# A change to a kernel

A Trainium2 kernel in raw Bass. Each change is traced through the code before it is run; then its result is given, and at the end why.

## The inputs

From the reference program:

~~~python
D_MODEL = 1024
BATCH = 1
SEQ = 1024
DEPTH = 1
CHUNK = 64
A_HEADS = 8
A_KV_HEADS = 2
A_HEAD_DIM = 64
A_GROUP = A_HEADS // A_KV_HEADS
A_WINDOW = 128
A_WIN_CHUNKS = A_WINDOW // CHUNK
A_KEYS = A_WIN_CHUNKS * CHUNK
B_HEADS = 4
B_HEAD_DIM = 128
CONV_WIDTH = 4
PEER_HEADS = 8
N_KEYS = 128
N_EXPERTS = N_KEYS * N_KEYS
PEER_QUERY_DIM = 256
PEER_TOPK = 16
PEER_TOKEN_BLOCK = 128
LN_EPS = 1e-5
NORM_EPS = 1e-6
DN_ALPHA = (2 * DEPTH) ** 0.25
DN_BETA = (8 * DEPTH) ** -0.25
A_Q_W = A_HEADS * A_HEAD_DIM
A_KV_W = A_KV_HEADS * A_HEAD_DIM
B_W = B_HEADS * B_HEAD_DIM
MIX_WIDTH = A_Q_W + B_W
IN_WIDTHS = (A_Q_W, A_KV_W, A_KV_W, 3 * B_W, B_W, B_HEADS, B_HEADS)
IN_PROJ_W = sum(IN_WIDTHS)
IN_SPLITS = tuple(int(s) for s in np.cumsum(IN_WIDTHS)[:-1])
kernel_name = 'hybrid_swa_gdn_peer_deepnorm'
_drawn_inputs = setup_inputs
def setup_inputs(seed: int = 0) -> dict:
    key = jax.random.key(seed)
    ks = jax.random.split(key, 20)
    f32 = jnp.float32
    L = DEPTH
    nrm = jax.random.normal
    x = nrm(ks[0], (BATCH, SEQ, D_MODEL), f32)
    ln_in_g = 1.0 + 0.02 * nrm(ks[1], (D_MODEL,), f32)
    ln_in_b = 0.02 * nrm(ks[2], (D_MODEL,), f32)
    col_scale = np.concatenate([np.ones(A_Q_W + A_KV_W), np.full(A_KV_W, DN_BETA),
                                np.ones(2 * B_W), np.full(B_W, DN_BETA),
                                np.ones(B_W + 2 * B_HEADS)]).astype(np.float32)
    w_in = nrm(ks[3], (L, D_MODEL, IN_PROJ_W), f32) * (D_MODEL ** -0.5) * jnp.asarray(col_scale)
    conv_w = nrm(ks[4], (L, CONV_WIDTH, 3 * B_W), f32) * (CONV_WIDTH ** -0.5)
    a_sinks = nrm(ks[5], (L, A_HEADS), f32)
    b_a_log = jnp.log(jax.random.uniform(ks[6], (L, B_HEADS), f32, minval=1.0, maxval=16.0))
    dt = jnp.exp(jax.random.uniform(ks[7], (L, B_HEADS), f32, minval=math.log(1e-3), maxval=math.log(1e-1)))
    b_dt_bias = dt + jnp.log(-jnp.expm1(-dt))
    b_norm_w = 1.0 + 0.02 * nrm(ks[8], (L, B_HEAD_DIM), f32)
    w_out = nrm(ks[9], (L, MIX_WIDTH, D_MODEL), f32) * (MIX_WIDTH ** -0.5) * DN_BETA
    ln1_g = 1.0 + 0.02 * nrm(ks[10], (L, D_MODEL), f32)
    ln1_b = 0.02 * nrm(ks[11], (L, D_MODEL), f32)
    w_query = nrm(ks[12], (L, D_MODEL, PEER_HEADS * PEER_QUERY_DIM), f32) * (D_MODEL ** -0.5)
    sub_keys = nrm(ks[13], (L, PEER_HEADS, 2, N_KEYS, PEER_QUERY_DIM // 2), f32) * ((PEER_QUERY_DIM // 2) ** -0.5)
    expert_u = nrm(ks[14], (L, N_EXPERTS, D_MODEL), f32) * (D_MODEL ** -0.5)
    expert_v = nrm(ks[15], (L, N_EXPERTS, D_MODEL), f32) * DN_BETA
    ln2_g = 1.0 + 0.02 * nrm(ks[16], (L, D_MODEL), f32)
    ln2_b = 0.02 * nrm(ks[17], (L, D_MODEL), f32)
    return {'x': x, 'ln_in_g': ln_in_g, 'ln_in_b': ln_in_b, 'w_in': w_in, 'conv_w': conv_w,
            'a_sinks': a_sinks, 'b_a_log': b_a_log, 'b_dt_bias': b_dt_bias, 'b_norm_w': b_norm_w,
            'w_out': w_out, 'ln1_g': ln1_g, 'ln1_b': ln1_b, 'w_query': w_query, 'sub_keys': sub_keys,
            'expert_u': expert_u, 'expert_v': expert_v, 'ln2_g': ln2_g, 'ln2_b': ln2_b}
def setup_inputs(seed=0):
    import zlib
    import numpy as np
    out = dict(_drawn_inputs(seed))
    spreads = {}
    factors = {'a_sinks': 4.608, 'b_norm_w': 3.216, 'ln2_g': 2.858, 'ln2_b': 2.874}
    for name, (base, spread) in spreads.items():
        noise = np.random.default_rng([zlib.crc32(name.encode()), seed]).standard_normal(out[name].shape)
        drawn = base * np.exp(spread * noise) if base else spread * noise
        out[name] = __import__('jax').numpy.asarray(drawn.astype(out[name].dtype))
    for name, factor in factors.items():
        out[name] = (out[name] * factor).astype(out[name].dtype)
    return out
~~~

## The kernel

This version passes the check below. Parts that the changes do not touch are left out, as marked.

~~~python
import concourse.bass as bass
from concourse import mybir
from collections import namedtuple
from contextlib import ExitStack
import numpy as np
P = 128
S = 1024
D = 1024
T = S // P
KD = D // P
CHUNK = 64
AH, AKV, AD = 8, 2, 64
BH, BD = 4, 128
TAPS = 4
PH, NK, TOPK = 8, 128, 16
SLOTS = PH * TOPK
NCQ = AH * AD // P
NCONV = 3 * BH
NZ = BH
IN_W = 2824
AV, CONV0, Z0 = NCQ, NCQ + 1, NCQ + 1 + NCONV
NPROJ = Z0 + NZ
# ... lines 23 to 28 left out
NV = 8
# ... lines 30 to 37 left out
VECTOR_AT = [0, 2, 4, 6, 9, 11, 13, 15, 17, 19, 21, 23, 25, 26, 28, 30, 32, 33, 35, 36, 38, 40, 42] + list(range(43, 51)) + [
# ... lines 39 to 45 left out
    at = {n: half + half % 2 for n, half in vector.items() if n < 23}
# ... lines 47 to 51 left out
EARLY_MIX_PE = phase(range(12), [64, 64, 74, 76, 80, 82, 84, 86, 88, 90, 92, 94])
LATE_MIX = phase(list(range(12, 23)) + list(range(31, 37)),
                 [1, 2, 3, 4, 5, 6, 6, 7, 8, 10, 12, 18, 19, 20, 21, 22, 24])
LATE_MIX_PE = tensor_phase(LATE_MIX, **route_phase(13, 2), n35=25)
NEXT_MIX = phase(list(range(23)) + list(range(31, 37)),
                 [25, 26, 28, 29, 30, 32, 33, 34, 36, 37, 38, 40, 41, 42, 44, 45, 46, 48, 48, 50, 52, 54, 55,
                  62, 63, 63, 63, 63, 63])
NEXT_MIX_PE = tensor_phase(NEXT_MIX, **route_phase(57, 2))
FIRST_TAIL = phase(range(37, 50), [27, 28, 31, 35, 37, 39, 42, 44, 47, 49, 52, 60, 63])
FIRST_TAIL_PE = {48: 60, 49: 63}
MIX = phase(list(range(23)) + list(range(31, 37)),
            [7, 9, 11, 13, 15, 17, 19, 21, 23, 25, 27, 29, 31, 33, 35, 36, 37, 39, 39, 41, 43, 45, 47,
             55, 57, 59, 60, 62, 63])
MIX_PE = tensor_phase(MIX, **route_phase(49, 1))
TAIL = phase(range(37, 50), [1, 3, 10, 14, 18, 20, 22, 26, 28, 30, 32, 50, 52])
TAIL_PE = {48: 51, 49: 54}
SUM_AT, ROWS_AT = 4, 6
# ... lines 69 to 85 stand in the diff
NORM_EPS = 1e-6
ALPHA = 2.0 ** 0.25
NEG = -1.0e30
FAR = 1.0e30
CONST_COLS = {}
_at = 0
for _name, _n in (("ident", P), ("upto", P), ("after", P), ("decay_mask", P), ("ones", 1), ("chunk_of", 2),
                  ("level", 6 * P), ("ident_a", P), ("dist", 192), ("iota50", 50), ("iota_first", NFIRST)):
    CONST_COLS[_name] = (_at, _at + _n)
    _at += _n
NCONST = _at
def pieces(table, half):
    halves = table if isinstance(table, dict) else dict(enumerate(table))
    return [n for n in sorted(halves) if halves[n] == half]
def ring_of(t, i):
    return LAST_RING[i] if isinstance(t, int) and t >= T - 3 else MIXED_RING[i]
def units_beside(n):
    if n < 0:
        return range(NCHUNK, NCHUNK + AHEAD)
    first = NCHUNK + AHEAD + sum(BESIDE[:n])
    return range(first, first + BESIDE[n])
def constant_table():
    t = np.zeros((P, NCONST), np.float32)
    def put(name, a):
        lo, hi = CONST_COLS[name]
        t[:, lo:hi] = a.reshape(a.shape[0], -1)
# ... lines 112 to 137 left out
def build(nc, consts, x, ln_in_g, ln_in_b, w_in, conv_w, a_sinks, b_a_log, b_dt_bias, b_norm_w, w_out,
# ... lines 139 to 142 left out
    with ctx:
        def sb(name, shape, dt=fp32, c=ctx):
            return c.enter_context(nc.sbuf_tensor(name, shape, dt))
# ... lines 146 to 148 left out
        s_dve = sem("s_dve")
        s_act = sem("s_act")
        s_pool = sem("s_pool")
        C = sb("C", [P, NCONST])
        def const(name):
            lo, hi = CONST_COLS[name]
            return C[:, lo:hi]
        ident = const("ident")
        banks = [ctx.enter_context(nc.psum_tensor(f"bank{i}", [P, 1024], fp32)) for i in range(4)]
        proj_dram = nc.dram_tensor("proj_dram", (P, NPROJ, S), fp32).ap()
        h_dram = nc.dram_tensor("h_dram", (T, P, D), fp32).ap()
        ak_dram = nc.dram_tensor("ak_dram", (P, CHUNK + S), fp32).ap()
        gates = sb("gates", [P, 2, T, BH])
        keys_dram = nc.dram_tensor("keys_dram", (P, 2 * PH * NK), fp32).ap()
        wq = sb("wq", [P, KD, 2 * PH * P])
        s_wq = sem("s_wq")
        U = sb("U", [P, NU, D])
        V = sb("V", [P, NV, D])
        ZH = sb("ZH", [P, 32 * NSTEP + NSTEP - 1 + D])
        Zb, hx = ZH[:, 0:32 * NSTEP + NSTEP - 1], ZH[:, 32 * NSTEP + NSTEP - 1:]
        z_columns = ZH[:, NSTEP - 1:NSTEP - 1 + 32 * NSTEP].rearrange("p (b s j c) -> p b s j c", b=2, s=4, j=4)
        turned_keys = ZH[:, 0:2 * PH * NK].rearrange("p (i n) -> p i n", n=NK)
        raw_keys = U[:, 6:8, :].rearrange("p a (i n) -> p (a i) n", n=P)
        wbuf = U[:, 0:4, :].rearrange("p b (k n) -> p b k n", n=P)
        ybuf = U[:, 4, 0:768].rearrange("p (b n) -> p b n", b=2)
# ... lines 174 to 181 stand in the diff
        p_tap0 = [sem(f"p_tap0{u}") for u in range(2)]
        p_conv = [sem(f"p_conv{u}") for u in range(2)]
        p_stored = [sem(f"p_stored{u}") for u in range(2)]
        s_keys = sem("s_keys")
        s_keys_ps = sem("s_keys_ps")
        XB = 4
        s_small = sem("s_small")
        s_tr_free = [sem(f"s_tr_free{u}") for u in range(2)]
        a = ExitStack()
        scope[0] = a
        bc = sb("bc", [P, 2 * D], c=a)
        xin = sb("xin", [P, XB, D], c=a)
        nhalf = sb("nhalf", [P, 8], c=a)
        zpad = sb("zpad", [P, CHUNK], c=a)
        nl = sb("nl", [P, T * BH], c=a)[:, :]
        st = sb("st", [P, XB, 18], c=a)
        wab = sb("wab", [P, KD, 8], c=a)
        abT = sb("abT", [8, S], c=a)
        cwr = sb("cwr", [TAPS * NCONV + 1, P], c=a)
        hb = sb("hb", [P, 2, BH], c=a)
        gt = sb("gt", [P, 6, T * BH], c=a)
# ... lines 203 to 222 left out
        NTAP = TAPS * NCONV
        w_in_v = w_in[0].rearrange("(k p) e -> p k e", p=P)
        x_v = x[0].rearrange("(t p) d -> t p d", p=P)
        unit_ps = [banks[3][:, 0:512], banks[3][:, 512:1024]]
        def before(v):
            c, p = UNITS[v][1:]
            return TAPS - 1 if c in CONVS and p else 0
        def columns_of(c):
            if c < NCQ:
                return [(64 * half, w_in_v[:, :, 64 * c + 256 * half:64 * c + 256 * half + 64]) for half in range(2)]
            return [(0, w_in_v[:, :, P * c:P * c + P])]
        def load_weights(act, load):
            for at, src in columns_of(LOADS[load]):
                act.dma_start(wbuf[:, load % 4, :, at:at + src.shape[2]], src).then_inc(p_w[load % 4], 16)
        def pe_unit(pe, v):
            load, c, p = UNITS[v]
            lo, n = PARTS[p]
            past = before(v)
            if p < 2:
                pe.wait_ge(p_w[load % 4], 16 * len(columns_of(c)))
                pe.sem_inc(p_w[load % 4], -16 * len(columns_of(c)))
            pe.wait_ge(p_psfree[v % 2], 1)
            pe.sem_inc(p_psfree[v % 2], -1)
            for k in range(KD):
                last = nc.tensor.matmul(unit_ps[v % 2][:, 0:past + n], wbuf[:, load % 4, k, :], hT[:, k, lo - past:lo + n],
                                        start=k == 0, stop=k == KD - 1)
            last.then_inc(p_ps[v % 2], 1)
        def act_store(act, v):
            c, p = UNITS[v][1:]
            lo, n = PARTS[p]
            act.wait_ge(s_act, 1)
            act.sem_inc(s_act, -1)
            dst = ak_dram[:, CHUNK + lo:CHUNK + lo + n] if c == NCQ else proj_dram[:, c - (c > NCQ), lo:lo + n]
            act.dma_start(dst, obuf[:, v % 2, 0:n]).then_inc(p_stored[v % 2], 16)
        def act_first(act, v):
            load, c, p = UNITS[v]
            n, past = PARTS[p][1], before(v)
# ... lines 260 to 262 left out
            if (p != 1 or c in LATE) and load + 4 < len(LOADS):
                load_weights(act, load + 4)
            if c in CONVS:
                i = c - CONVS[0] + (TAPS - 1) * NCONV
                nc.scalar.activation(ybuf[:, u, 0:n], unit_ps[u][:, past:past + n], ACT.Copy,
                                     scale=cw[:, i:i + 1]).then_inc(p_tap0[u], 1)
                return
            act.wait_ge(p_stored[u], 16)
            act.sem_inc(p_stored[u], -16)
            if c < CONVS[0]:
                nc.scalar.copy(obuf[:, u, 0:n], unit_ps[u][:, 0:n]).then_inc(s_act, 1)
            else:
                nc.scalar.activation(ybuf[:, u, 0:n], unit_ps[u][:, 0:n], ACT.Silu).then_inc(s_act, 1)
                act.wait_ge(s_act, 1)
                act.sem_inc(s_act, -1)
                nc.scalar.activation(obuf[:, u, 0:n], ybuf[:, u, 0:n], ACT.Copy, scale=cw[:, NTAP:NTAP + 1]).then_inc(s_act, 1)
            act_store(act, v)
            act.sem_inc(p_psfree[u], 1)
        def act_second(act, v):
            c, p = UNITS[v][1:]
            u = v % 2
            if c not in CONVS:
                return
            act.wait_ge(p_conv[u], 1)
            act.sem_inc(p_conv[u], -1)
            act.wait_ge(p_stored[u], 16)
            act.sem_inc(p_stored[u], -16)
            nc.scalar.activation(obuf[:, u, 0:PARTS[p][1]], ybuf[:, u, 0:PARTS[p][1]], ACT.Silu).then_inc(s_act, 1)
            act_store(act, v)
        def dve_unit(dve, v):
            c, p = UNITS[v][1:]
            n, past = PARTS[p][1], before(v)
            u = v % 2
            if c not in CONVS:
                return
            dve.wait_ge(p_tap0[u], 1)
            dve.sem_inc(p_tap0[u], -1)
            for back in range(1, TAPS):
                i = c - CONVS[0] + (TAPS - 1 - back) * NCONV
                y = ybuf[:, u, 0:n] if past else ybuf[:, u, back:n]
                ps = unit_ps[u][:, past - back:past - back + n] if past else unit_ps[u][:, 0:n - back]
                nc.vector.scalar_tensor_tensor(y, ps, cw[:, i:i + 1], y, ALU.mult, ALU.add).then_inc(s_dve, 1)
                dve.wait_ge(s_dve, 1)
# ... lines 306 to 333 stand in the diff
            if c < CONVS[0]:
                nc.scalar.copy(late_obuf[u], ps).then_inc(s_act, 1)
            else:
                nc.scalar.activation(late_obuf[u], ps, ACT.Silu).then_inc(s_act, 1)
                act.wait_ge(s_act, 1)
                act.sem_inc(s_act, -1)
                nc.scalar.activation(late_obuf[u], late_obuf[u], ACT.Copy, scale=norm_w).then_inc(s_act, 1)
            act.wait_ge(s_act, 1)
# ... lines 342 to 348 stand in the diff
                def load_rows(i):
                    u = i % XB
                    if i >= XB:
                        sp.wait_ge(s_x_free[u], 1)
                        sp.sem_inc(s_x_free[u], -1)
                        sp.wait_ge(s_h_out[u], 16)
                        sp.sem_inc(s_h_out[u], -16)
                    sp.dma_start(xin[:, u, :], x_v[i]).then_inc(s_x[u], 16)
                load_rows(0)
                sp.dma_start(bc[:, 0:D], ln_in_g.partition_broadcast(P)).then_inc(s_small, 16)
                sp.dma_start(bc[:, D:2 * D], ln_in_b.partition_broadcast(P)).then_inc(s_small, 16)
                load_rows(1)
                sp.dma_start(C[:, :], consts).then_inc(s_const, 16)
                load_rows(2)
                sp.dma_start(cwr[0:NTAP, :], conv_w[0].rearrange("t (c p) -> (t c) p", p=P)).then_inc(s_small, 16)
                sp.dma_start(cwr[NTAP:NTAP + 1, :], b_norm_w).then_inc(s_small, 16)
# ... lines 365 to 390 left out
            def _(dve):
                def tile_statistics(u):
# ... lines 393 to 402 left out
                    nc.vector.tensor_scalar(st[:, u, 14:15], st[:, u, 13:14], LN_EPS, None, ALU.add).then_inc(s_root_in, 1)
                def tile_factor(u):
                    dve.wait_ge(s_root, 1)
                    dve.sem_inc(s_root, -1)
                    nc.vector.tensor_scalar(st[:, u, 15:16], st[:, u, 12:13], st[:, u, 14:15], -1.0,
                                            ALU.mult, ALU.mult).then_inc(s_stats[u], 1)
                def tile_affine(u):
                    dve.wait_ge(s_norm[u], 1)
                    dve.sem_inc(s_norm[u], -1)
                    nc.vector.tensor_tensor(xin[:, u, :], xin[:, u, :], bc[:, 0:D], ALU.mult).then_inc(s_dve, 1)
                    dve.wait_ge(s_dve, 1)
                    dve.sem_inc(s_dve, -1)
                    nc.vector.tensor_tensor(xin[:, u, :], xin[:, u, :], bc[:, D:2 * D], ALU.add).then_inc(s_dve, 1)
# ... lines 416 to 421 left out
                for i in range(T):
# ... lines 423 to 427 left out
                    if i == 0:
                        dve.wait_ge(s_cw, 1)
                        dve.sem_inc(s_cw, -1)
                        dve.sem_inc(p_psfree[0], 1)
                        dve.sem_inc(p_psfree[1], 1)
# ... lines 433 to 436 left out
                nc.vector.tensor_tensor(g4(0), tok[:, :, 0, :], hb[:, 0, :].unsqueeze(1).to_broadcast([P, T, BH]),
                                        ALU.add).then_inc(s_dve, 1)
                dve.wait_ge(s_dve, 1)
                dve.sem_inc(s_dve, -1)
                nc.vector.scalar_tensor_tensor(gt[:, 1, :], gt[:, 0, :], -1.0, gt[:, 0, :], ALU.mult, ALU.min).then_inc(s_dve, 1)
# ... lines 442 to 453 left out
                nc.vector.tensor_tensor(gt[:, 4, :], gt[:, 4, :], gt[:, 5, :], ALU.add).then_inc(s_dve, 1)
# ... lines 455 to 459 left out
                nc.vector.tensor_tensor(nl, nl, gt[:, 5, :], ALU.add).then_inc(s_dve, 1)
                dve.wait_ge(s_dve, 1)
                dve.sem_inc(s_dve, -1)
                nc.vector.tensor_tensor(nl, nl, gt[:, 4, :], ALU.mult).then_inc(s_dve, 1)
                dve.wait_ge(s_dve, 1)
                dve.sem_inc(s_dve, -1)
                nc.vector.tensor_tensor(nl, nl, gt[:, 1, :], ALU.mult).then_inc(s_dve, 1)
                dve.wait_ge(s_dve, 1)
                dve.sem_inc(s_dve, -1)
                nc.vector.scalar_tensor_tensor(gt[:, 0, :], gt[:, 0, :], 0.0, nl, ALU.max, ALU.add).then_inc(s_dve, 1)
                dve.wait_ge(s_dve, 1)
                dve.sem_inc(s_dve, -1)
                nc.vector.tensor_scalar(hb[:, 1, :], hb[:, 1, :], -1.0, None, ALU.mult).then_inc(s_dve, 1)
                dve.wait_ge(s_dve, 1)
                dve.sem_inc(s_dve, -1)
                nc.vector.tensor_tensor(gates[:, 0, :, :], g4(0), hb[:, 1, :].unsqueeze(1).to_broadcast([P, T, BH]),
                                        ALU.mult).then_inc(s_dve, 1)
                dve.wait_ge(s_dve, 1)
                dve.sem_inc(s_dve, -1)
                nc.vector.tensor_scalar(gt[:, 2, :], gt[:, 2, :], 1.0, None, ALU.add).then_inc(s_dve, 1)
# ... lines 480 to 484 left out
                for v in range(NCHUNK):
                    dve_unit(dve, v)
            @block.tensor
            def _(pe):
# ... lines 489 to 491 left out
                nc.tensor.transpose(banks[3][:, 512:512 + NTAP + 1], cwr[:, :], ident[0:NTAP + 1, 0:NTAP + 1]).then_inc(s_cw_ps, 1)
# ... lines 493 to 506 left out
                for half in range(2):
                    for k in range(KD):
                        last = nc.tensor.matmul(banks[2][0:8, 512 * half:512 * half + 512], wab[:, k, :],
                                                hT[:, k, 512 * half:512 * half + 512], start=k == 0, stop=k == KD - 1)
# ... lines 511 to 524 left out
                for v in range(T - 2, NCHUNK):
                    pe_unit(pe, v)
            @block.scalar
            def _(act):
                for u in range(2):
                    act.sem_inc(p_stored[u], 16)
# ... lines 531 to 534 left out
                nc.scalar.copy(cw, banks[3][:, 512:512 + NTAP + 1]).then_inc(s_cw, 1)
                def normalize(u):
                    act.wait_ge(s_stats[u], 1)
                    act.sem_inc(s_stats[u], -1)
                    nc.scalar.activation(xin[:, u, :], xin[:, u, :], ACT.Identity, bias=st[:, u, 15:16],
                                         scale=st[:, u, 14:15]).then_inc(s_norm[u], 1)
                def keep(i):
# ... lines 542 to 545 left out
                    nc.scalar.copy(hT[:, :, i * P:(i + 1) * P],
# ... lines 547 to 564 left out
                nc.scalar.copy(abT[:, :], banks[2][0:8, :]).then_inc(s_abT, 1)
# ... lines 566 to 568 left out
                nc.scalar.activation(gt[:, 2, :], gt[:, 2, :], ACT.Exp, scale=-1.0).then_inc(s_act, 1)
# ... lines 570 to 572 left out
                nc.scalar.activation(gt[:, 3, :], gt[:, 1, :], ACT.Copy, bias=1.0).then_inc(s_act, 1)
# ... lines 574 to 582 left out
                for half in range(2):
                    act.wait_ge(s_keys_ps, 1)
                    act.sem_inc(s_keys_ps, -1)
                    nc.scalar.copy(turned_keys[:, 8 * half:8 * half + 8, :].rearrange("p a n -> p (a n)"),
# ... lines 587 to 589 left out
                for v in range(T - 2, NCHUNK):
                    act_first(act, v)
                    act_second(act, v - 1)
                act_second(act, NCHUNK - 1)
                for u in range(2):
                    act.wait_ge(p_stored[u], 16)
# ... lines 596 to 600 left out
        arena = sb("arena", [P, ARENA], c=b)
# ... lines 602 to 643 left out
                return turned_keys[:, hp, :]
            return keys_part[0][:, hp, :] if hp < 12 else keys_part[1][:, hp - 12, :]
        raw = sb("raw", [P, NPROJ, P], c=b)
        X, XT, Pm = (raw[:, CONV0 + 4 * i:CONV0 + 4 * i + 4, :] for i in range(3))
        zt = raw[:, Z0:Z0 + NZ, :]
        akt = sb("akt", [P, CHUNK + P], c=b)
        vtok = sb("vtok", [P, 2, P], c=b)
        sml = sb("sml", [P, 64], c=b)
        att = sb("att", [P, 32], c=b)
        St = sb("St", [P, BH, P], c=b)
        pre = sb("pre", [P, D], c=b)
        pr = pre[:, :].rearrange("p (h n) -> p h n", n=256)
        sc = pr[:, :, CHUNK:CHUNK + 192]
        prT = pre[:, :].rearrange("p (i n) -> p i n", n=P)
        h1n = sb("h1n", [P, D], c=b)
        h1c = sb("h1c", [P, D], c=b)
# ... lines 660 to 665 stand in the diff
        egate = sb("egate", [P, SLOTS], c=b)
        eidx = sb("eidx", [P, 2, SLOTS], u32, c=b)
        eidxT = sb("eidxT", [P, 2, P], u32, c=b)
        dots = sb("dots", [P, 2, SLOTS], c=b)
        actT = sb("actT", [P, P], c=b)
        gl = actT
        v_rows = [V[:, 0:4, :], V[:, 4:8, :], view(0, 4, D), view(4 * D, 4, D)]
        norm_w = dots[:, 1, 0:1]
        st2 = stb
        b0 = banks[0]
        g = [banks[1][:, 0:512], banks[1][:, 512:1024], banks[2][:, 0:512], banks[2][:, 512:1024]]
        acc_ps = banks[3]
        heads = lambda a: a.rearrange("p (h n) -> p h n", h=BH)
        flat = lambda a: a.rearrange("p a n -> p (a n)")
        SS, RS, EG = sml[:, 0:8], sml[:, 8:16], sml[:, 16:32]
        CO = sml[:, 32:52].rearrange("p (c h) -> p c h", h=BH)
        NG4, SO = sml[:, 52:56], sml[:, 56:60]
        e_gc, e_rest, e_last = EG[:, 0:4], EG[:, 4:8], EG[:, 8:16]
        MX, SE, DEN, RD = att[:, 0:8], att[:, 8:16], att[:, 16:24], att[:, 24:32]
# ... lines 685 to 792 left out
        def bc3(a, n=P):
            return a.unsqueeze(2).to_broadcast([a.shape[0], a.shape[1], n])
# ... lines 795 to 816 left out
        with nc.Block() as block:
            @block.sync
            def _(sp):
# ... lines 820 to 827 left out
                def loads(t):
                    sp.wait_ge(b_raw_free, 1)
                    sp.sem_inc(b_raw_free, -1)
                    sp.dma_start(raw[:, :, :], proj_dram[:, :, bass.ts(t, P)]).then_inc(b_raw, 16)
# ... lines 832 to 876 left out
            def _(pool):
# ... lines 878 to 891 left out
                def v_wide(e, c):
                    ring = c // 4 % 4
                    token = c % 4 * NSTEP + c // 4
                    index = rows(ap=eidxT[:, e, token:token + 1], axis=0)
                    if ring < 2:
# ... lines 897 to 899 left out
                        pool.indirect_dma_start(V[:, c % 16, :], None, expert_v[0], index).then_inc(g_v[c % 16 // 2], 16)
                    else:
# ... lines 902 to 904 left out
                        pool.indirect_dma_start(U[:, c % 16 - 8, :], None, expert_v[0], index).then_inc(g_u[c % 16 - 8], 16)
# ... lines 906 to 948 left out
            def _(pe):
# ... lines 950 to 969 left out
                def scores(hh):
                    lo = 64 * hh
                    for i in range(4):
                        last = nc.tensor.matmul(b0[:, 256 * i:256 * i + 192], raw[lo:lo + 64, i, :], akt[lo:lo + 64, :],
# ... lines 974 to 989 left out
                def chunk_values(c):
                    lo = 64 * c
                    for h in range(BH):
                        last = nc.tensor.matmul(g[2][lo:lo + 64, h * P:(h + 1) * P], wk[:, BH + h, lo:lo + 64], St[:, h, :],
                                                start=True, stop=True)
                    last.then_inc(b_vps, 1)
                def chunk_output(c):
                    lo = 64 * c
                    pe.wait_ge(b_vnew, 1)
                    pe.sem_inc(b_vnew, -1)
                    for h in range(BH):
                        o = g[3][lo:lo + 64, h * P:(h + 1) * P]
                        nc.tensor.matmul(o, qk_ch[:, 4 + h, lo:lo + 64], St[:, h, :], start=True, stop=False, skip_group_check=True)
                        nc.tensor.matmul(o, intraT[lo:lo + 64, h, lo:lo + 64], vnew[lo:lo + 64, h, :],
                                         start=False, stop=True, skip_group_check=True)
                    for h in range(BH):
                        last = nc.tensor.matmul(g[0][:, h * P:(h + 1) * P], kdec[lo:lo + 64, h, :], vnew[lo:lo + 64, h, :],
# ... lines 1007 to 1060 left out
                        nc.tensor.matmul(g[3][:, 4:8], const("after"), gate, start=True, stop=True)
# ... lines 1062 to 1086 left out
                        nc.tensor.matmul(g[2], const("after"), bI, start=True, stop=True).then_inc(b_kk, 1)
# ... lines 1088 to 1257 left out
                for s in range(USEG):
# ... lines 1259 to 1261 left out
                    if s in LATE_SLOTS:
                        late_pe(pe, LATE_SLOTS.index(s))
                pe.wait_ge(p_psfree[0], 1)
                pe.wait_ge(p_psfree[1], 1)
# ... lines 1266 to 1290 left out
            def _(act):
                def probs(hh):
                    act.wait_ge(b_sc_s, 1)
                    act.sem_inc(b_sc_s, -1)
                    for i in range(4):
                        h = 4 * hh + i
                        nc.scalar.activation(pr[:, i, CHUNK:CHUNK + 192], sc[:, i, :], ACT.Exp, bias=MX[:, h:h + 1],
                                             scale=float(AD) ** -0.5, accum_out=DEN[:, h:h + 1]).then_inc(s_act, 1)
# ... lines 1299 to 1305 left out
                def turned():
                    act.wait_ge(b_prT_ps, 1)
                    act.sem_inc(b_prT_ps, -1)
                    nc.scalar.copy(flat(prT), b0[:, :]).then_inc(b_prT_done, 1)
                def level():
                    act.wait_ge(b_lvP, 1)
                    act.sem_inc(b_lvP, -1)
                    nc.scalar.copy(flat(Pm), g[0]).then_inc(b_lvPs, 1)
                def piece(n, t):
                    qT = qT_of[1 if streamed(t) else 0]
                    if n == 0:
# ... lines 1317 to 1320 left out
                        nc.scalar.copy(vtok[:, 0, :], g[3][:, 128:256]).then_inc(s_act, 1)
# ... lines 1322 to 1329 left out
                    elif n == 2:
                        act.wait_ge(b_tokT, 1)
                        act.sem_inc(b_tokT, -1)
                        nc.scalar.copy(flat(qk_ch[:, 0:8, :]), banks[1][:, :]).then_inc(s_act, 1)
                        nc.scalar.copy(flat(qk_ch[:, 8:12, :]), g[2]).then_inc(s_act, 1)
# ... lines 1335 to 1349 left out
                    elif n == 10:
# ... lines 1351 to 1354 left out
                        nc.scalar.copy(flat(wk), banks[1][:, :]).then_inc(b_wk_done, 1)
                        act.wait_ge(b_yaT_ps, 1)
                        act.sem_inc(b_yaT_ps, -1)
                        nc.scalar.copy(flat(yT[:, 0:4, :]), b0[:, 512:1024]).then_inc(b_yT_a, 1)
# ... lines 1359 to 1370 left out
                    elif n == 21:
                        act.wait_ge(b_norm_in, 1)
                        act.sem_inc(b_norm_in, -1)
                        nc.scalar.activation(pre[:, :], pre[:, :], ACT.Identity, bias=stb[:, 15:16], scale=stb[:, 14:15]).then_inc(b_normed, 1)
                    elif n == 22:
                        act.wait_ge(b_h1T_ps, 1)
                        act.sem_inc(b_h1T_ps, -1)
                        nc.scalar.copy(flat(h1T), b0[:, :]).then_inc(b_h1T, 1)
                    elif n == 26:
                        act.wait_ge(b_q_ps, 1)
                        act.sem_inc(b_q_ps, -1)
                        nc.scalar.copy(flat(qT[:, 0:8, :]), banks[1][:, :]).then_inc(b_qT, 1)
                    elif n == 30:
                        act.wait_ge(b_q_ps, 1)
                        act.sem_inc(b_q_ps, -1)
                        nc.scalar.copy(flat(qT[:, 8:16, :]), banks[2][:, :]).then_inc(b_qT, 1)
# ... lines 1387 to 1391 left out
                def rows_ahead():
                    nc.scalar.copy(hx, h1n[:, :]).then_inc(b_hx, 1)
# ... lines 1394 to 1396 left out
                def fill(q):
                    act.wait_ge(g_zfree, 1)
                    act.sem_inc(g_zfree, -1)
                    last = nc.scalar.copy(z_columns[:, q % 2, :, :, 0], columns[:, q, :, :])
# ... lines 1401 to 1407 left out
                def drain():
                    act.wait_ge(g_accps, 1)
                    act.sem_inc(g_accps, -1)
                    nc.scalar.copy(pre[:, :], acc_ps[:, :]).then_inc(s_act, 1)
# ... lines 1412 to 1415 left out
                def weights(behind=True):
# ... lines 1417 to 1424 left out
                    nc.scalar.copy(actT[:, :], b0[:, 0:P]).then_inc(s_act, 1)
# ... lines 1426 to 1433 left out
                def norm():
                    act.wait_ge(t_norm_in, 1)
                    act.sem_inc(t_norm_in, -1)
                    nc.scalar.activation(pre[:, :], pre[:, :], ACT.Identity, bias=st2[:, 15:16], scale=st2[:, 14:15]).then_inc(t_normed, 1)
# ... lines 1438 to 1452 left out
                            if ahead > 1:
                                at(MIX_PE, half, t + 2)
                        if 4 <= s <= 24 and s % 4 == 0:
                            fill(1 + s // 4)
                act.sem_inc(g_zfree, 2)
                for v in units_beside(-1):
                    act_first(act, v)
                for n in range(NPIECE):
                    piece(n, 0)
                    for v in units_beside(n - 1):
                        act_second(act, v)
                    for v in units_beside(n):
                        act_first(act, v)
                    if n == 47:
                        for u in range(2):
                            act.wait_ge(p_stored[u], 16)
# ... lines 1469 to 1486 stand in the diff
                act.sem_inc(g_vfree[0], 1)
                act.sem_inc(g_vfree[1], 1)
                act.sem_inc(b_projected, 1)
                act.wait_ge(g_zero, 1)
                act.sem_inc(g_zero, -1)
                weights(False)
                for s in range(VSEG):
                    if s in (4, 8, 12):
                        fill(1 + s // 4)
                    for half in (2 * (USEG + s), 2 * (USEG + s) + 1):
                        at(SCALAR_AT, half, 1)
                        at(EARLY_MIX_PE, half, 2)
                for s in range(USEG):
                    for half in (2 * s, 2 * s + 1):
                        at(LATE_MIX_PE, half, 2)
                        if LATE_MIX_PE[22] == half:
# ... lines 1503 to 1526 left out
            def _(dve):
                def soften(hh, t):
                    dve.wait_ge(b_sc_ps, 1)
                    dve.sem_inc(b_sc_ps, -1)
                    for i in range(4):
                        nc.vector.scalar_tensor_tensor(sc[:, i, :], const("dist"), -float(AD) ** 0.5 * 2.0 ** -(4 * hh + i + 1),
                                                       b0[:, 256 * i:256 * i + 192], ALU.mult, ALU.add).then_inc(s_dve, 1)
# ... lines 1534 to 1546 left out
                    nc.vector.tensor_scalar(mx, mx, -float(AD) ** -0.5, None, ALU.mult).then_inc(s_dve, 1)
                    dve.wait_ge(s_dve, 1)
                    dve.sem_inc(s_dve, -1)
                    nc.vector.tensor_tensor(se, sink[:, 0, 4 * hh:4 * hh + 4], mx, ALU.add).then_inc(s_dve, 1)
# ... lines 1551 to 1557 left out
                def divide(hh):
# ... lines 1559 to 1561 left out
                    nc.vector.tensor_tensor(d, d, SE[:, 4 * hh:4 * hh + 4], ALU.add).then_inc(s_dve, 1)
# ... lines 1563 to 1569 left out
                    nc.vector.tensor_tensor(ytok[:, 256 * hh:256 * hh + 256].rearrange("p (h d) -> p h d", d=AD),
                                            b0[:, 0:256].rearrange("p (h d) -> p h d", d=AD), bc3(r, AD), ALU.mult).then_inc(s_dve, 1)
                    dve.wait_ge(s_dve, 1)
                    dve.sem_inc(s_dve, -1)
                def mask(l):
                    nc.vector.tensor_tensor(ML[:, l % 2, :, :], MT, per_head(const("level")[:, l * P:(l + 1) * P]), ALU.mult).then_inc(s_dve, 1)
# ... lines 1576 to 1595 left out
                def new_values(c):
                    lo = 64 * c
                    dve.wait_ge(b_vps, 1)
                    dve.sem_inc(b_vps, -1)
                    nc.vector.tensor_tensor(vnew[lo:lo + 64, :, :], wk[lo:lo + 64, 0:BH, :], heads(g[2])[lo:lo + 64],
                                            ALU.subtract).then_inc(b_vnew, 1)
                def new_state(c):
                    nc.vector.tensor_tensor(St[:, :, :], St[:, :, :], bc3(e_last[:, 4 * c:4 * c + 4]), ALU.mult).then_inc(s_dve, 1)
                    dve.wait_ge(s_dve, 1)
                    dve.sem_inc(s_dve, -1)
                    nc.vector.tensor_tensor(St[:, :, :], St[:, :, :], heads(g[0]), ALU.add).then_inc(s_dve, 1)
                    dve.wait_ge(s_dve, 1)
                    dve.sem_inc(s_dve, -1)
                def statistics(x, st, s_root_in):
# ... lines 1610 to 1616 left out
                    nc.vector.tensor_scalar(st[:, 14:15], st[:, 13:14], LN_EPS, None, ALU.add).then_inc(s_dve, 1)
# ... lines 1618 to 1620 left out
                def norm_factors(st, s_root, s_norm_in):
# ... lines 1622 to 1626 left out
                    nc.vector.tensor_scalar(st[:, 15:16], st[:, 12:13], st[:, 14:15], -1.0, ALU.mult, ALU.mult).then_inc(s_dve, 1)
# ... lines 1628 to 1640 left out
                def piece(n, t):
                    beta = gates[:, 1, t, :]
                    top, itop, ftop, cand, cid, best, ibest, fbest, fex, den, eq, first, eq_first = lists_for(t)
                    if n == 0:
                        nc.vector.tensor_tensor(gU, per_head(const("upto")), bc3(gates[:, 0, t, :]), ALU.mult).then_inc(s_dve, 1)
                        nc.vector.tensor_tensor(bI, per_head(ident), bc3(beta), ALU.mult).then_inc(s_dve, 1)
                        nc.vector.tensor_scalar(NG4, gates[:, 0, t, :], -1.0, None, ALU.mult).then_inc(s_dve, 1)
# ... lines 1648 to 1650 left out
                    elif n == 1:
# ... lines 1652 to 1656 left out
                        nc.vector.tensor_scalar(SS, SS, NORM_EPS, None, ALU.add).then_inc(s_dve, 1)
# ... lines 1658 to 1664 left out
                    elif n == 2:
# ... lines 1666 to 1672 left out
                        nc.vector.tensor_scalar(CO[:, 0, :], RS[:, 0:4], float(BD) ** -0.5, None, ALU.mult).then_inc(s_dve, 1)
                        nc.vector.tensor_copy(CO[:, 2, :], RS[:, 4:8]).then_inc(s_dve, 1)
                        nc.vector.tensor_tensor(CO[:, 3, :], RS[:, 4:8], e_rest, ALU.mult).then_inc(s_dve, 1)
                        nc.vector.tensor_tensor(CO[:, 4, :], RS[:, 4:8], e_gc, ALU.mult).then_inc(s_dve, 1)
                        dve.wait_ge(s_dve, 4)
                        dve.sem_inc(s_dve, -4)
                        nc.vector.tensor_tensor(CO[:, 1, :], CO[:, 0, :], e_gc, ALU.mult).then_inc(s_dve, 1)
                        nc.vector.tensor_tensor(CO[:, 4, :], CO[:, 4, :], beta, ALU.mult).then_inc(s_dve, 1)
                        dve.wait_ge(s_dve, 2)
                        dve.sem_inc(s_dve, -2)
                        for dst, src, i in ((qk_tok[:, 0:4, :], g[0], 0), (qk_tok[:, 4:8, :], g[0], 1), (qk_tok[:, 8:12, :], g[1], 2),
                                            (kdec, g[1], 3), (kbe, g[1], 4)):
                            nc.vector.tensor_tensor(dst, heads(src), bc3(CO[:, i, :]), ALU.mult).then_inc(s_dve, 1)
                        nc.vector.tensor_tensor(vb, heads(g[2]), bc3(beta), ALU.mult).then_inc(s_dve, 1)
# ... lines 1687 to 1689 left out
                    elif n == 4:
# ... lines 1691 to 1697 left out
                        nc.vector.tensor_tensor(MT, DT, heads(g[2]), ALU.mult).then_inc(s_dve, 1)
                        dve.wait_ge(s_dve, 1)
                        dve.sem_inc(s_dve, -1)
                        nc.vector.tensor_tensor(MT, MT, heads(g[0]), ALU.mult).then_inc(s_dve, 1)
                        dve.wait_ge(s_dve, 1)
                        dve.sem_inc(s_dve, -1)
                        nc.vector.tensor_tensor(intraT, DT, heads(g[1]), ALU.mult).then_inc(s_dve, 1)
# ... lines 1705 to 1738 left out
                    elif n == 15:
# ... lines 1740 to 1744 left out
                        nc.vector.tensor_scalar(SO, SO, 1.0 / BD, NORM_EPS, ALU.mult, ALU.add).then_inc(s_dve, 1)
# ... lines 1746 to 1748 left out
                    elif n == 16:
# ... lines 1750 to 1754 left out
                        nc.vector.tensor_tensor(on, heads(g[3]), bc3(SO), ALU.mult).then_inc(b_on_ready, 1)
                    elif n == 17:
                        dve.wait_ge(b_onT_ps, 1)
                        dve.sem_inc(b_onT_ps, -1)
                        nc.vector.tensor_tensor(yT[:, 4:8, :], zt, heads(g[1]), ALU.mult).then_inc(s_dve, 1)
# ... lines 1760 to 1764 left out
                    elif n == 20:
# ... lines 1766 to 1769 left out
                        nc.vector.scalar_tensor_tensor(pre[:, :], pre[:, :], ALPHA, b0[:, :], ALU.mult, ALU.add).then_inc(s_dve, 1)
# ... lines 1771 to 1775 left out
                    elif n == 22:
# ... lines 1777 to 1780 left out
                        nc.vector.tensor_tensor(pre[:, :], pre[:, :], banks[1][:, :], ALU.mult).then_inc(s_dve, 1)
                        dve.wait_ge(s_dve, 1)
                        dve.sem_inc(s_dve, -1)
                        nc.vector.tensor_tensor(h1n[:, :], pre[:, :], banks[2][:, :], ALU.add).then_inc(s_dve, 1)
# ... lines 1785 to 1815 left out
                    elif n == 37:
# ... lines 1817 to 1819 left out
                        nc.vector.tensor_scalar(ftop[:, :, 0, :], ftop[:, :, 0, :], float(NK), None, ALU.mult).then_inc(s_dve, 1)
# ... lines 1821 to 1823 left out
                        for dst, src, table in ((cand, tv, PAIR_ROWS), (cid, ftop, PAIR_ROWS), (first, ftop, FIRST_ROWS)):
                            for i0, i1, w, at in table:
                                o = dst[:, :, at:at + (i1 - i0) * w].rearrange("p h (i j) -> p h i j", j=w)
                                nc.vector.tensor_tensor(o, src[:, :, 0, i0:i1].unsqueeze(3).to_broadcast([P, PH, i1 - i0, w]),
                                                        src[:, :, 1, 0:w].unsqueeze(2).to_broadcast([P, PH, i1 - i0, w]),
                                                        ALU.add).then_inc(s_dve, 1)
# ... lines 1830 to 1856 left out
                    elif 40 <= n <= 47:
# ... lines 1858 to 1865 left out
                        for rank, width, places, hits, ids in halves:
                            nc.vector.tensor_tensor(hits, hits, ids[:, h, :].unsqueeze(1).to_broadcast([P, 8, width]),
                                                    ALU.mult).then_inc(s_dve, 1)
# ... lines 1869 to 1876 left out
                    elif n == 48:
# ... lines 1878 to 1891 left out
                        nc.vector.tensor_tensor(egate_n[:, :].rearrange("p (h k) -> p h k", h=PH), best,
                                                den[:, 1, :].unsqueeze(2).to_broadcast([P, PH, TOPK]), ALU.mult).then_inc(s_dve, 1)
# ... lines 1894 to 1903 left out
                def dot(t, c, rows=h1c[:, :]):
                    dve.wait_ge(g_u[c % NU], u_arrived(t, c))
                    ins = nc.vector.tensor_tensor_reduce(out=U[:, c % NU, :], in0=U[:, c % NU, :], in1=rows, scale=1.0,
                                                         scalar=0.0, op0=ALU.mult, op1=ALU.add, accum_out=dots[:, 0, c:c + 1])
# ... lines 1908 to 1911 left out
                def dot_halves(t, c, rows):
                    dve.wait_ge(g_u[c % NU], u_arrived(t, c))
                    for half in range(2):
                        lo = D // 2 * half
                        ins = nc.vector.tensor_tensor_reduce(out=U[:, c % NU, lo:lo + D // 2], in0=U[:, c % NU, lo:lo + D // 2],
                                                             in1=rows[:, lo:lo + D // 2], scale=1.0, scalar=0.0, op0=ALU.mult,
                                                             op1=ALU.add, accum_out=dots[:, half, c:c + 1])
                    if c == SLOTS - 1:
# ... lines 1920 to 1922 left out
                        nc.vector.tensor_tensor(dots[:, 0, :], dots[:, 0, :], dots[:, 1, :], ALU.add).then_inc(g_dots, 1)
# ... lines 1924 to 1929 left out
                def next_rows(src, s_free):
                    nc.vector.tensor_copy(h1c[:, :], src).then_inc(s_dve, 1)
# ... lines 1932 to 1938 left out
                def scale_gates():
                    dve.wait_ge(g_gelu, 1)
                    dve.sem_inc(g_gelu, -1)
                    nc.vector.tensor_tensor(gl[:, :], gl[:, :], egate[:, :], ALU.mult).then_inc(s_dve, 1)
# ... lines 1943 to 1948 left out
                def norm():
# ... lines 1950 to 1953 left out
                    nc.vector.tensor_tensor(pre[:, :], pre[:, :], banks[1][:, :], ALU.mult).then_inc(s_dve, 1)
                    dve.wait_ge(s_dve, 1)
                    dve.sem_inc(s_dve, -1)
                    nc.vector.tensor_tensor(pre[:, :], pre[:, :], banks[2][:, :], ALU.add).then_inc(s_dve, 1)
# ... lines 1958 to 1992 left out
                nc.vector.tensor_scalar(sink[:, 1, :], sink[:, 0, :], float(AD) ** 0.5, None, ALU.mult).then_inc(s_dve, 1)
                nc.vector.memset(vtok[:, 1, :], 0.0).then_inc(s_dve, 1)
                nc.vector.memset(St[:, :, :], 0.0).then_inc(s_dve, 1)
                dve.wait_ge(s_dve, 3)
                dve.sem_inc(s_dve, -3)
                for n in range(NPIECE):
                    piece(n, 0)
                    for v in units_beside(n - 1):
                        dve_unit(dve, v)
                next_rows(h1n[:, :], b_h1n_free)
                next_gates()
                for s in range(USEG):
                    if s == USEG - 1:
                        dve.wait_ge(k_stored, 16)
                        nc.vector.memset(Zb, 0.0).then_inc(g_zero, 1)
                    dot(0, 4 * s)
# ... lines 2009 to 2014 stand in the diff
                    at(EARLY_MIX, 2 * s + 1, 2)
                scale_gates()
                at(VECTOR_AT, 2 * USEG, 1)
                seeded()
                next_rows(h1n[:, :], b_h1n_free)
                for half in range(2 * USEG + 1, 2 * (USEG + VSEG)):
                    at(EARLY_MIX, half, 2)
                    at(VECTOR_AT, half, 1)
                next_gates()
                for half in range(2 * USEG):
                    dot(1, 2 * half)
                    dot(1, 2 * half + 1)
                    at(LATE_MIX, half, 2)
                    at(FIRST_TAIL, half, 2)
                    at(NEXT_MIX, half, 3)
                with dve.Fori(0, T - 4) as t:
                    segment(t + 2, 2)
                for r in range(2, NRING):
# ... lines 2033 to 2043 left out
def kernel(**inputs):
# ... lines 2045 to 2052 left out
    for name in _INS:
        a = _np.ascontiguousarray(inputs[name])
        arrays[f"in_{name}"] = a
        args.append(nc.dram_tensor(f"in_{name}", a.shape, _mybir.dt.from_np(a.dtype), kind="ExternalInput").ap())
# ... lines 2057 to 2060 left out
~~~

## The check

Each version is built for the chip and then run in the instruction-level simulator with its race detector on. The run must end, and the outputs must be finite and agree with the reference within bounds. A version can fail by a data race, a semaphore race, a deadlock, NaN or inf, wrong values, a read of memory that it has not written, or a refusal by the build. The simulator fills memory that was never written with NaN and refuses most reads of bytes that still belong to an earlier tile.

## Change 1, to the kernel above

~~~diff
--- before.py
+++ after.py
@@ -69,17 +69,18 @@
 CONVS = range(6, 18)
 NCHUNK = 22
 PARTS = [(0, 256), (256, 384), (640, 384)]
-LATE = [c for c in range(NCHUNK) if c not in CONVS]
-LATER = list(CONVS) + LATE
+LATE_CONVS = range(14, 18)
+LATE = list(LATE_CONVS) + [c for c in range(NCHUNK) if c not in CONVS]
+LATER = list(CONVS) + [c for c in range(NCHUNK) if c not in CONVS]
 LOADS = list(range(NCHUNK)) + LATER
 UNITS = [(c, c, 0) for c in range(NCHUNK)] + [(NCHUNK + i, c, p) for i, c in enumerate(LATER) for p in (1, 2)
                                               if p == 1 or c not in LATE]
-LATE_SLOTS = [1, 3, 5, 7, 9, 25, 26, 27, 28, 29]
+LATE_SLOTS = [1, 3, 5, 7, 9, 11, 13, 15, 24, 25, 26, 27, 28, 29]
 AHEAD = 2
 BESIDE = [1] * 23 + [0] * 8 + [1] * 11 + [0] * 8
 for _n in (1, 2, 10, 13, 14, 15, 20, 21):
     BESIDE[_n] += 1
-for _n in (1, 2, 10, 13, 14, 15, 20, 21, 40, 41):
+for _n in (1, 2, 10, 11, 13, 14, 15, 17, 18, 19, 20, 21, 40, 41):
     BESIDE[_n] -= 1
 ARENA = 8192
 LN_EPS = 1e-5
@@ -174,8 +175,9 @@
         obuf = U[:, 5, 0:768].rearrange("p (b n) -> p b n", b=2)
         cw = U[:, 4, 768:768 + TAPS * NCONV + 1]
         hT = V
-        late_wbuf = V[:, :, 0:512].rearrange("p k (b n) -> p b k n", n=P)
-        late_obuf = [V[:, 3 * u:3 * u + 3, 512:640] for u in range(2)]
+        late_wbuf = V[:, :, 0:384].rearrange("p k (b n) -> p b k n", n=P)
+        late_ybuf = [V[:, 2 * u:2 * u + 2, 384:576] for u in range(2)]
+        late_obuf = [V[:, 2 * u + 4:2 * u + 6, 384:576] for u in range(2)]
         p_w = [sem(f"p_w{u}") for u in range(4)]
         p_ps = [sem(f"p_ps{u}") for u in range(2)]
         p_psfree = [sem(f"p_psfree{u}") for u in range(2)]
@@ -306,28 +308,60 @@
                 dve.sem_inc(s_dve, -1)
             dve.sem_inc(p_conv[u], 1)
             dve.sem_inc(p_psfree[u], 1)
+        def late_second(act, i):
+            c, u = LATE[i], i % 2
+            lo, n = PARTS[2]
+            act.wait_ge(p_conv[u], 1)
+            act.sem_inc(p_conv[u], -1)
+            if i >= 2:
+                act.wait_ge(p_stored[u], 16)
+                act.sem_inc(p_stored[u], -16)
+            nc.scalar.activation(late_obuf[u], late_ybuf[u], ACT.Silu).then_inc(s_act, 1)
+            act.wait_ge(s_act, 1)
+            act.sem_inc(s_act, -1)
+            dst = proj_dram[:, c - 1, lo:lo + n]
+            act.dma_start(dst.rearrange("p (k n) -> p k n", n=192), late_obuf[u]).then_inc(p_stored[u], 16)
+        def late_dve(dve, i, late_taps):
+            c, u = LATE[i], i % 2
+            n = PARTS[2][1]
+            dve.wait_ge(p_tap0[u], 1)
+            dve.sem_inc(p_tap0[u], -1)
+            for back in range(1, TAPS):
+                ps = unit_ps[u][:, TAPS - 1 - back:TAPS - 1 - back + n].rearrange("p (k n) -> p k n", n=192)
+                tap = late_taps[:, TAPS - 1 - back, c - LATE_CONVS[0]:c - LATE_CONVS[0] + 1]
+                nc.vector.scalar_tensor_tensor(late_ybuf[u], ps, tap, late_ybuf[u], ALU.mult, ALU.add).then_inc(s_dve, 1)
+                dve.wait_ge(s_dve, 1)
+                dve.sem_inc(s_dve, -1)
+            dve.sem_inc(p_conv[u], 1)
+            dve.sem_inc(p_psfree[u], 1)
         def late_weights(act, i):
             for at, src in columns_of(LATE[i]):
-                act.dma_start(late_wbuf[:, i % 4, :, at:at + src.shape[2]], src).then_inc(p_w[i % 4], 16)
+                act.dma_start(late_wbuf[:, i % 3, :, at:at + src.shape[2]], src).then_inc(p_w[i % 3], 16)
         def late_pe(pe, i):
             c, u = LATE[i], i % 2
             lo, n = PARTS[2]
-            pe.wait_ge(p_w[i % 4], 16 * len(columns_of(c)))
-            pe.sem_inc(p_w[i % 4], -16 * len(columns_of(c)))
+            past = TAPS - 1 if c in CONVS else 0
+            pe.wait_ge(p_w[i % 3], 16 * len(columns_of(c)))
+            pe.sem_inc(p_w[i % 3], -16 * len(columns_of(c)))
             pe.wait_ge(p_psfree[u], 1)
             pe.sem_inc(p_psfree[u], -1)
             for k in range(KD):
-                last = nc.tensor.matmul(unit_ps[u][:, 0:n], late_wbuf[:, i % 4, k, :], hT[:, k, lo:lo + n],
+                last = nc.tensor.matmul(unit_ps[u][:, 0:past + n], late_wbuf[:, i % 3, k, :], hT[:, k, lo - past:lo + n],
                                         start=k == 0, stop=k == KD - 1)
             last.then_inc(p_ps[u], 1)
-        def late_act(act, i, norm_w):
+        def late_act(act, i, norm_w, late_taps):
             c, u = LATE[i], i % 2
             lo, n = PARTS[2]
-            ps = unit_ps[u][:, 0:n].rearrange("p (k n) -> p k n", n=P)
+            past = TAPS - 1 if c in CONVS else 0
+            ps = unit_ps[u][:, past:past + n].rearrange("p (k n) -> p k n", n=192)
             act.wait_ge(p_ps[u], 1)
             act.sem_inc(p_ps[u], -1)
-            if i + 4 < len(LATE):
-                late_weights(act, i + 4)
+            if i + 3 < len(LATE):
+                late_weights(act, i + 3)
+            if c in CONVS:
+                nc.scalar.activation(late_ybuf[u], ps, ACT.Copy,
+                                     scale=late_taps[:, TAPS - 1, c - LATE_CONVS[0]:c - LATE_CONVS[0] + 1]).then_inc(p_tap0[u], 1)
+                return
             if i >= 2:
                 act.wait_ge(p_stored[u], 16)
                 act.sem_inc(p_stored[u], -16)
@@ -342,7 +376,7 @@
             act.sem_inc(s_act, -1)
             act.sem_inc(p_psfree[u], 1)
             dst = ak_dram[:, CHUNK + lo:CHUNK + lo + n] if c == NCQ else proj_dram[:, c - (c > NCQ), lo:lo + n]
-            act.dma_start(dst.rearrange("p (k n) -> p k n", n=P), late_obuf[u]).then_inc(p_stored[u], 16)
+            act.dma_start(dst.rearrange("p (k n) -> p k n", n=192), late_obuf[u]).then_inc(p_stored[u], 16)
         with nc.Block() as block:
             @block.sync
             def _(sp):
@@ -660,6 +694,7 @@
         sink = sb("sink", [P, 2, AH], c=b)
         lnr = sb("lnr", [4 * KD, P], c=b)
         stb = sb("stb", [P, 16], c=b)
+        late_taps = sb("late_taps", [P, TAPS, len(LATE_CONVS)], c=b)
         eidx_n = sb("eidx_n", [P, SLOTS], u32, c=b)
         eidxT_n = sb("eidxT_n", [P, P], u32, c=b)
         egate_n = sb("egate_n", [P, SLOTS], c=b)
@@ -1469,18 +1504,22 @@
                             act.sem_inc(p_stored[u], -16)
                         act.sem_inc(b_projected, 1)
                         nc.scalar.copy(norm_w, cw[:, NTAP:NTAP + 1]).then_inc(s_act, 1)
-                        act.wait_ge(s_act, 1)
-                        act.sem_inc(s_act, -1)
+                        taps = cw[:, 0:NTAP].rearrange("p (t c) -> p t c", c=NCONV)
+                        nc.scalar.copy(late_taps[:, :, :], taps[:, :, LATE_CONVS[0] - CONVS[0]:LATE_CONVS[-1] + 1 - CONVS[0]]).then_inc(s_act, 1)
+                        act.wait_ge(s_act, 2)
+                        act.sem_inc(s_act, -2)
                         for k in range(NU // 2):
                             act.sem_inc(g_ufree[k], 1)
-                        for i in range(4):
+                        for i in range(3):
                             late_weights(act, i)
                 for s in range(USEG):
                     for half in (2 * s, 2 * s + 1):
                         at(SCALAR_AT, half, 1)
                         at(EARLY_MIX_PE, half, 2)
                     if s - 1 in LATE_SLOTS:
-                        late_act(act, LATE_SLOTS.index(s - 1), norm_w)
+                        late_act(act, LATE_SLOTS.index(s - 1), norm_w, late_taps)
+                    if s - 3 in LATE_SLOTS and LATE_SLOTS.index(s - 3) < len(LATE_CONVS):
+                        late_second(act, LATE_SLOTS.index(s - 3))
                 for u in range(2):
                     act.wait_ge(p_stored[u], 16)
                     act.sem_inc(p_stored[u], -16)
@@ -2009,6 +2048,8 @@
                     dot(0, 4 * s + 1)
                     at(VECTOR_AT, 2 * s, 1)
                     at(EARLY_MIX, 2 * s, 2)
+                    if s - 2 in LATE_SLOTS and LATE_SLOTS.index(s - 2) < len(LATE_CONVS):
+                        late_dve(dve, LATE_SLOTS.index(s - 2), late_taps)
                     dot(0, 4 * s + 2)
                     dot(0, 4 * s + 3)
                     at(VECTOR_AT, 2 * s + 1, 1)
~~~

### Trace

1. Hunks in order.
   - Constants: `LATE` grows from 10 to 14 chunks (14..17 first). `LATER` keeps its order, `LATE_SLOTS` becomes 14 slots, and four more `BESIDE` entries drop.
   - V views: `late_wbuf` goes to columns 0:384 (three slots). New `late_ybuf` and resized `late_obuf` share columns 384:576.
   - Functions: `late_second` and `late_dve` are new; `late_weights`, `late_pe` and `late_act` get ring 3, `past` and a conv branch.
   - Store: the final DMA is re-split by 192.
   - SBUF: `late_taps` [128, 4, 4] is added.
   - ACT: taps are copied at n == 47, three prefetches are issued, and `late_second` runs at s-3.
   - DVE: `late_dve` runs at s-2.

2. Unit counts. `UNITS` has 22 part-0 units, then 8 convs × 2 + 4 + 10 = 30, so 52. `BESIDE` sums 23 + 11 + 8 - 14 = 28; entries 11, 17, 18, 19, 40, 41 are 0 and none is negative. `NCHUNK + AHEAD` = 24, and 24 + 28 = 52, so every unit is issued. The last nonempty entry is 39, so its `act_second` runs at n = 40, before the drain at n == 47.

3. Early weight ring. Conv 14 part 1 is now its chunk's only remaining unit. Does its slot still get refilled? `if (p != 1 or c in LATE)` is true for it, and `load + 4` is loaded once. Convs 6..13 refill at p = 2. `pe_unit` waits on `p_w` at p < 2 only, once per load. `load_weights` reads `LOADS[load]`, and load 22+i is `LATER[i]`, matching `UNITS`.

4. V layout. hT is V, [128, 8, 1024]. Late matmuls read columns `lo - past` = 637 to 1024, or 640 to 1024. Weights take 0:384. ybuf takes rows 0:2 and 2:4, obuf rows 4:6 and 6:8, columns 384:576. Nothing reaches 637. Part-1 units read 253..639; do any remain when the late weights land? The loads are issued by ACT at n == 47, after `act_first` of every unit, whose psum results come from completed matmuls, and after both `p_stored` waits. Those reads are over.

5. Late weight ring of three. ACT prefetches i = 0, 1, 2; `late_act(i)` waits `p_ps[u]`, then loads i+3 into the slot that matmul i just finished reading. PE's wait and decrement on `p_w[i % 3]` precede that matmul, so no two loads share the count. Chunks 0..3 use two DMAs and 32 on both sides. The last load is i = 13, issued by `late_act(10)`. Early loads all ended with `p_w` at 0.

6. Conv arithmetic. The output has 3 + 384 = 387 fp32 columns, 1548 B, within one 2 KiB bank; the moving size is below 512. Column 3+m is token 640+m. ACT takes [3:387] with tap 3; back = 1, 2, 3 take [2:386], [1:385], [0:384] with taps 2, 1, 0, as `dve_unit` does. `late_taps[:, t, c-14]` is copied from conv columns 8:12, and c - 6 = 8 + (c - 14). Views are [128, 2, 192] on PSUM, ybuf, obuf and DRAM alike. Chunk c >= 14 goes to `proj_dram[:, c - 1]`, equal to `c - (c > NCQ)`.

7. Operands. The DVE instruction has one PSUM tensor, one SBUF tensor and a [P,1] scalar, all at partition 0. The Trainium skill's PSUM page allows one PSUM tensor input on VectorE. The ACT output is fp32 in SBUF.

8. Taps lifetime. cw lives in U row 4, which gathers overwrite. Both copies increment s_act; `act.wait_ge(s_act, 2)` precedes the `g_ufree` increments. DVE reads `late_taps` after `p_tap0`, which ACT posts later. That closes both directions.

9. First late trips. PE emits i = 0, 1, 2, 3 at s = 1, 3, 5, 7; ACT taps at 2, 4, 6, 8; DVE at 3, 5, 7, 9; `late_second` at 4, 6, 8, 10. Is ybuf[0] rewritten for i = 2 (s = 6) before Silu of i = 0 read it? That Silu ran at s = 4 with a s_act wait behind it. At s = 8, i = 3 reuses ybuf[1], read at s = 6. DVE's chained taps each wait on s_dve, so read-after-write holds. `p_conv` follows the last of those waits.

10. Store counters. `p_stored` starts at 0 for both u. Seconds 0 and 1 skip the wait and store; second 2 waits [0], second 3 waits [1] at s = 10. `late_act(4)` at s = 10 waits [0], filled by second 2 at s = 8. `late_act(5)` at s = 12 waits [1], filled at s = 10. Later trips alternate; one 16 per u remains for the closing waits.

11. PSUM ownership. `p_psfree[u]` is 1 on entry. PE i = 2 at s = 5 needs DVE's release of i = 0 at s = 3; i = 4 at s = 9 needs DVE s = 7; i = 5 at s = 11 needs DVE s = 9. From i = 4 ACT releases. The two unit_ps halves are distinct banks, and DVE reads a half only after ACT's `p_tap0`, so no two engines meet there. At the end PE's waits on both `p_psfree` are fed by i = 12 and 13.

12. Can the new cross waits close a cycle? DVE piece 4 at half 9 (s = 4) may need ACT at half 9 (s = 4). ACT's late work at s = 4 follows that half: its `late_second(0)` needs DVE s = 3 and its `late_act(1)` needs PE s = 3. Both are behind. At s = 6 ACT waits on DVE s = 5, past half 10; its only odd piece (half 9) had its ACT part by s = 4. At s = 8, piece half 13 had ACT at 13 (s = 6); at s = 10, half 17 had 17 (s = 8). `late_dve` at s waits on ACT s-1. Every edge points back. New slots 11, 13, 15, 24 keep the one-segment lag; the PE piece bodies there are left out, though pieces shown use banks 0 to 2.

13. DRAM ordering. Part 2 covers tokens 640..1023, tiles 5 to 7. Late conv stores end before the second `act.sem_inc(b_projected, 1)`, the same release the part-2 q and z chunks already needed for the same raw load. The load-side wait is left out. Tile 4 ends at 640.

14. Space. Visible bytes per partition: C 6612 + 4·NFIRST, gates 256, wq 65536, U and V 65536 (NU = 8), ZH 8316, arena 32768, raw 10752, pre/h1n/h1c 12288, and the smaller tensors 10496, for 212560 + 4·NFIRST. Usable is about 208 KiB. `late_taps` adds 64, giving 212624 + 4·NFIRST. That fits for NFIRST up to about 50; it indexes a subset of the 50 pairs. Further tensors in left-out lines cannot be counted, so this stays a small residual risk.

15. Weighing. No printed line yields a fault. The riskiest new access is DVE accumulating into `late_ybuf` and reading unit_ps across three engines; `p_tap0`, the s_dve waits, and `p_conv` with `p_psfree` close it. Tight SBUF and unseen PE pieces are the remaining doubts. The forecast is a pass.

Verdict before the run: it passes the check (chance of passing: 85 in 100).

### Result

The version passed the check. It also gave the right result on a Trainium2 chip.

## Why change 1 passed

A near version deadlocked:

~~~text
DeadlockException: Deadlock detected!
simulate(): machine quiescent with 5 timeline(s) still parked — deadlock:
  Core 0: DVE waits for ACT, ACT waits for PE, PE waits for DVE.
  The program has branches, so an instruction said to be still to come may never run.
  Core 0: DVE is stuck at I-14735 (EventSemaphore, just before kernel.py:332): p_tap00 (Sem112) is 0 and must be >= 1. ACT I-12886 (Activation, kernel.py:362) would add 1, but comes 7 instructions after I-12877, where ACT is stuck.
[cut]
~~~

From that version to this one:

~~~diff
--- before.py
+++ after.py
@@ -1519,6 +1519,6 @@
                     if s - 1 in LATE_SLOTS:
                         late_act(act, LATE_SLOTS.index(s - 1), norm_w, late_taps)
-                    if s - 2 in LATE_SLOTS and LATE_SLOTS.index(s - 2) < len(LATE_CONVS):
-                        late_second(act, LATE_SLOTS.index(s - 2))
+                    if s - 3 in LATE_SLOTS and LATE_SLOTS.index(s - 3) < len(LATE_CONVS):
+                        late_second(act, LATE_SLOTS.index(s - 3))
                 for u in range(2):
                     act.wait_ge(p_stored[u], 16)
@@ -2049,8 +2049,8 @@
                     at(VECTOR_AT, 2 * s, 1)
                     at(EARLY_MIX, 2 * s, 2)
+                    if s - 2 in LATE_SLOTS and LATE_SLOTS.index(s - 2) < len(LATE_CONVS):
+                        late_dve(dve, LATE_SLOTS.index(s - 2), late_taps)
                     dot(0, 4 * s + 2)
                     dot(0, 4 * s + 3)
-                    if s - 1 in LATE_SLOTS and LATE_SLOTS.index(s - 1) < len(LATE_CONVS):
-                        late_dve(dve, LATE_SLOTS.index(s - 1), late_taps)
                     at(VECTOR_AT, 2 * s + 1, 1)
                     at(EARLY_MIX, 2 * s + 1, 2)
~~~

The riskiest spot is the DVE-ACT-PE ring around each late convolution. ACT posts `p_tap0` in `late_act`, placed under `if s - 1 in LATE_SLOTS`, after both of its halves of that segment.

The near version ran `late_dve` in that same segment, under `s - 1`, ahead of `at(VECTOR_AT, 2 * s + 1, 1)` and `at(EARLY_MIX, 2 * s + 1, 2)`. Its message shows DVE parked because `p_tap00` is 0. The Activation that would raise it is 7 instructions beyond ACT's stuck point, ACT waits for PE, and PE waits for DVE. Likely PE needs a DVE piece queued behind `late_dve`; the cut message does not name it.

Here `late_dve` runs under `s - 2`. The tap for slot 1 is posted when ACT ends segment 2, and DVE asks for it in segment 3, after its even-half pieces. `late_second` moves to `s - 3`, segment 4, so ACT's `p_conv` wait again looks one segment back. Buffers still hold: `late_ybuf[0]` is read at segment 4 and rewritten at 6, and `p_psfree[0]`, released at 3, is needed at 5.

The rule comes from code and message: each queue runs in program order, so a wait must not stand ahead of work its own producer needs. The chip run passed as well.

The trace in hindsight. The forecast was right. Step 12 decided it: it compared the segment of every new cross wait and found that "Every edge points back". Steps 9 to 11 supplied the numbers for it: taps at 2, 4, 6, 8, DVE at 3, 5, 7, 9, `late_second` at 4, 6, 8, 10. Step 12 rested partly on left-out lines, since the scalar table and most PE piece bodies are not printed; step 13 did not see the load-side wait, and step 14 could not complete its total. The result settles these doubts for this version: no cycle, no DRAM race, and enough SBUF. The recounts hold: 52 units, a `BESIDE` sum of 28, 212560 bytes plus 4·NFIRST.

To carry over. When work that passes between engines is slotted into an existing segment schedule, compare where each engine's wait and its producer stand within the segment, and check that no piece the producer depends on is queued behind that wait.
